# A change to a kernel

A Trainium2 kernel in raw Bass. Each change is traced through the code before it is run; then its result is given, and at the end why.

## The inputs

From the reference program:

~~~python
D_MODEL = 2048
BATCH = 1
SEQ = 256
DEPTH = 1
CHUNK = 64
N_META = 16
Q_BLOCK = 128
EPS = 1e-6
D_SSM = D_MODEL // 2
SSM_GROUP = 16
N_SSM_GROUPS = D_SSM // SSM_GROUP
SSM_STATE = 64
DT_MIN = 1e-3
DT_MAX = 1e-1
MLA_HEADS = 8
QK_NOPE = 128
QK_ROPE = 64
V_HEAD = 128
Q_LORA = 512
KV_LORA = 256
D_ATTN = MLA_HEADS * V_HEAD
ROPE_BASE = 10000.0
D_MIX = D_SSM + D_ATTN
D_IN = D_SSM + Q_LORA + KV_LORA + QK_ROPE
D_FF = 5504
CONV_W = 3
_first_inputs = first_inputs
_narrow_inputs = first_inputs
DEPTH_2 = 2
HEAD_DIM = 128
N_MIXERS = 4
HEADS_PER_MIXER = D_MODEL // HEAD_DIM // N_MIXERS
GROUP_WIDTH = HEADS_PER_MIXER * HEAD_DIM
MIX_WIDTH = N_MIXERS * GROUP_WIDTH
ROPE_THETA = 500000.0
ROPE_FRACTION = 4
NSA_KV_WIDTH = HEAD_DIM
NSA_CMP_BLOCK = 32
NSA_CMP_STRIDE = 16
NSA_CMP_HIDDEN = 256
NSA_SLC_BLOCK = 64
NSA_TOPK = 16
NSA_LOCAL_BLOCKS = 2
NSA_WINDOW = 512
DIFF_QK_DIM = HEAD_DIM // 2
D_FF_2 = 5632
CONV_WIDTH = 3
NEG_INF = -1e30
FORCE_SCORE = 1e9
def setup_inputs(seed=0):
    out = dict(first_inputs(seed))
    for name, value in second_inputs(seed + 1).items():
        if name != "x":
            out[name + "_2"] = value
    return out
def setup_inputs(seed=0):
    import zlib
    import numpy as np
    out = dict(_drawn_inputs(seed))
    spreads = {}
    factors = {'lam_re': 3.229,
     'norm_mix_pre_2': 8.0,
     'norm_mix_post_2': 8.0,
     'norm_mlp_pre_2': 8.0,
     'norm_mlp_post_2': 8.0,
     'nsa_pe_k_2': 8.0,
     'nsa_pe_v_2': 8.0,
     'nsa_cmp_k1_2': 8.0,
     'nsa_cmp_k2_2': 8.0,
     'nsa_cmp_v1_2': 8.0,
     'nsa_cmp_v2_2': 7.11,
     'fox_forget_bias_2': 8.0,
     'diff_lambda_2': 8.0,
     'diff_norm_2': 64.0,
     'mlp_conv_b_2': 28.234}
    for name, (base, spread) in spreads.items():
        noise = np.random.default_rng([zlib.crc32(name.encode()), seed]).standard_normal(out[name].shape)
        drawn = base * np.exp(spread * noise) if base else spread * noise
        out[name] = jnp.asarray(drawn.astype(out[name].dtype))
    for name, factor in factors.items():
        out[name] = (out[name] * factor).astype(out[name].dtype)
    return out
~~~

## The kernel

This version passes the check below. Parts that the changes do not touch are left out, as marked.

~~~python
import math
from contextlib import ExitStack
import concourse.bass as bass
import numpy as np
from concourse import mybir
F32 = mybir.dt.float32
F32R = mybir.dt.float32r
ALU = mybir.AluOpType
ACT = mybir.ActivationFunctionType
P = 128
D = 2048
DC = D // P
TILE = 2048
RAW = 4
EPS = 1e-6
NEG = -1e30
META, SEQ = 16, 256
# ... lines 18 to 37 left out
T2 = SEQ
# ... lines 39 to 42 left out
SCALE_DIFF = 64 ** -0.5
# ... lines 44 to 49 left out
N1 = sum(TILES1.values()) + 2 * sum(PASSES1) + DC * len(PASSES1)
# ... lines 51 to 56 left out
        at = [slots + h for h in range(halves)]
# ... lines 58 to 97 left out
    at = 0
# ... lines 99 to 109 left out
    for name, count, each in (("in", 15, 1), ("sums", 1, 1), ("q_b", 1, 4), ("sums", 1, 1), ("q_b", 2, 4), ("k_b", 1, 8), ("rstd_t", 1, 1),
                              ("rope", 1, 5), ("v_b", 1, 6)):
# ... lines 112 to 117 left out
TK = T1 - META + 2
def back_plan():
    plan, uses, banks = [], {}, 0
    for kind, count, each in (("glu", TILES1["glu"], 0), ("w_out", TILES1["w_out"], 2)):
# ... lines 122 to 125 left out
    at = 0
# ... lines 127 to 134 left out
PLAN1, USE1, USES1 = back_plan()
PLAN2, USE2, USES2 = mixer_plan()
N2 = len(PLAN2)
NM2 = PLAN2.index(("up", 0, TILE, [], None))
FIRST2 = (0, NM2)
# ... lines 140 to 152 left out
V2 = {}
# ... lines 154 to 157 left out
    V2[_name] = _at
# ... lines 159 to 187 left out
        self.issued = 0
        self.serial = 0
        self.stopped = False
    def at(self, name, shape, offset, dtype=F32):
        self.serial += 1
        return self.nc.alloc_sbuf_tensor_at(f"{name}_{self.serial}", shape, dtype, offset=self.base + offset)
R_RAW = 0
R_WHI = R_RAW + RAW * TILE * 4
R_X = R_WHI + RAW * TILE * 4
CH = T1 * 4
R_XN = R_X + 16 * CH
R_F = R_XN + 32 * CH
# ... lines 200 to 202 left out
R_V = R_C + (R_C_SIZE + 31) // 32 * 32
R_S = R_V + (max(NV1, NV2) * 4 + 31) // 32 * 32
R_END = 212864
def build(nc, ins, outs, dbg=None, upto=None):
    ctx = ExitStack()
    with ctx:
        b = Builder(nc, ctx)
        assert R_S + 24000 < R_END, (R_S, R_END)
        sem = lambda n: ctx.enter_context(nc.semaphore(n))
        w_loaded = [sem(f"w_loaded{s}") for s in range(RAW)]
        w_hi = sem("w_hi")
        w_lo = sem("w_lo")
        w_used = sem("w_used")
        bank_free = sem("bank_free")
        stream_sems = [*w_loaded, w_hi, w_lo, w_used, bank_free]
        raw = b.at("raw", [P, RAW, TILE], R_RAW)
        wboth = b.at("w_split", [P, 2, RAW, TILE], R_RAW, F32R)
        wlo, whi = wboth[:, 0, :, :], wboth[:, 1, :, :]
        eps = b.at("eps", [P, 1], R_END - 64)
        unused = b.at("unused", [P, 1], R_END - 32)
        G = [ctx.enter_context(nc.psum_tensor(f"gemm{s}", [P, 512], F32)) for s in range(RAW)]
        A = [ctx.enter_context(nc.psum_tensor(f"att{s}", [P, 512], F32)) for s in range(4)]
# ... lines 225 to 233 left out
            def sem(self, name):
                s = nc.alloc_semaphore(f"{self.name}_{name}")
                self.sems.append(s)
                return s
# ... lines 238 to 248 left out
        xT = b.at("xT", [P, DC, T1], R_X)
# ... lines 250 to 256 left out
        def cst(name, n):
            at = cur["map"][name]
            return c0[:, at:at + n] if at < HEAD else cur["c"][:, at - HEAD:at - HEAD + n]
        NB = TILES1["w_in"] + TILES1["q_b"] + TILES1["kv_b"]
        UB = USES0
# ... lines 262 to 291 left out
        rstd_t = b.at("rstd_kv_tok", [P, 4], R_V + NV1 * 4 + 24)
# ... lines 293 to 347 left out
        tail = slice(META, T1)
# ... lines 349 to 771 left out
                def hi(n):
                    act.wait_ge(w_loaded[slot(n)], 16 * (n // RAW + 1))
                    if n >= RAW:
                        act.wait_ge(w_used, n - (RAW - 1))
                    wide = TILE if n < NB else PLAN1[n - NB][2]
                    act.copy(whi[:, slot(n), 0:wide], raw[:, slot(n), 0:wide]).then_inc(w_hi, 1)
                def root(std, bank_, dim):
                    act.activation(std, bank_[:, 0:T1], ACT.Sqrt, bias=eps[:, 0:1], scale=1.0 / dim).then_inc(rooted, 1)
# ... lines 780 to 946 left out
                def lo(n):
                    wide = TILE if n < NB else PLAN1[n - NB][2]
                    dve.wait_ge(w_hi, n + 1)
                    dve.tensor_tensor(wlo[:, slot(n), 0:wide], raw[:, slot(n), 0:wide], whi[:, slot(n), 0:wide].bitcast(F32),
                                      ALU.subtract).then_inc(w_lo, 1)
# ... lines 952 to 1068 left out
                def low(dst, src, gain_, high):
                    return dve.scalar_tensor_tensor(out=dst, in0=src, scalar=gain_, in1=high.bitcast(F32), op0=ALU.mult, op1=ALU.subtract)
# ... lines 1071 to 1076 left out
                def invert(std, k):
                    dve.wait_ge(rooted, k)
                    return dve.reciprocal(std, std).then_inc(inverted, 1)
# ... lines 1080 to 1142 left out
                dve.tensor_copy(rstd_t[:, 0:3], bank(USE0["rstd_t", 0])[:, 0:3]).then_inc(bank_free, 1)
# ... lines 1144 to 1237 left out
        v2 = b.at("vec2", [P, NV2], R_V)
        R_XT, R_FT = R_XN + 2 * DC * T2 * 4, R_F + 2 * DC * T2 * 4
        by_token = b.at("by_token", [P, 4], R_XT + 992)
        root_t, nought = by_token[:, 0:2], by_token[:, 2:4]
        c2 = b.at("const2", [P, NC2 - HEAD], R_C + 4 * HEAD)
        xp1 = b.at("x_pair1", [P, 2, DC, TK], R_XN, F32R)
        fp1 = b.at("f_pair1", [P, 2, DC, T2], R_F, F32R)
        sq1 = b.at("sq1", [P, 4, TK], R_S + 4 * CH)
# ... lines 1246 to 1252 left out
        ac1 = b.at("acted1", [P, 2, T2], R_S + 21 * CH)
        hid1 = b.at("hidden1", [P, 2, T2], R_S + 23 * CH)
# ... lines 1255 to 1260 stand in the diff
        pass_of1 = lambda j: max(p for p in range(len(PASSES1)) if up_at1[p] <= j)
        last = len(PASSES1) - 1
# ... lines 1263 to 1273 stand in the diff
            gain = lambda name, c: v1[:, V1[name] + c:V1[name] + c + 1]
# ... lines 1275 to 1290 stand in the diff
            def _(pool):
                pool.wait_ge(x_squared, 1)
                for c in range(1, DC):
                    pool.wait_ge(x_squared, c + 1)
# ... lines 1295 to 1303 stand in the diff
                    pe.matmul(out, whi[:, slot(n), at:at + P], hi_, start=start, stop=False)
                    pe.matmul(out, whi[:, slot(n), at:at + P], lo_, start=False, stop=False)
                    return pe.matmul(out, wlo[:, slot(n), at:at + P], hi_, start=False, stop=stop)
# ... lines 1307 to 1312 left out
                def out_step(t, k):
# ... lines 1314 to 1323 stand in the diff
                for t in range(2):
                    pe.wait_ge(w_lo, NB + 5 + t)
                    pe.wait_ge(bank_free, UB + USE1["w_out", t] - 2)
# ... lines 1327 to 1347 left out
                for n in range(NB + 20, N1):
# ... lines 1349 to 1388 left out
                    elif c >= 2:
                        pe.wait_ge(w_hi, n + 1)
                        pe.wait_ge(bank_free, UB + use - 3)
                        for j in range(np_):
                            pair_high(use, n, j, fp1, every)
                        pe.wait_ge(w_lo, n + 1)
# ... lines 1395 to 1414 stand in the diff
                    act.wait_ge(w_loaded[slot(n)], 16 * (n // RAW + 1))
                    act.wait_ge(w_used, n - (RAW - 1))
                    act.copy(whi[:, slot(n), 0:wide_of(n)], raw[:, slot(n), 0:wide_of(n)]).then_inc(w_hi, 1)
                def root(std, bank_, after, count, dim, little=eps):
                    act.wait_ge(after, count)
                    act.activation(std, bank_[:, 0:TK], ACT.Sqrt, bias=little[:, 0:1], scale=1.0 / dim).then_inc(rooted, 1)
# ... lines 1421 to 1448 left out
                for n in range(NB + 20, N1):
# ... lines 1450 to 1455 left out
                    if kind == "up":
# ... lines 1457 to 1466 left out
                        else:
# ... lines 1468 to 1470 left out
                            act.activation(cg1[:, j % 2, :], ug[:, j % 2, TK - T2:TK], ACT.Identity, bias=gain("conv_b", j),
                                           scale=gain("conv2", j)).then_inc(ident, 1)
                    elif k // DC == last:
# ... lines 1474 to 1483 stand in the diff
                    dve.wait_ge(w_hi, n + 1)
                    dve.tensor_tensor(wlo[:, slot(n), 0:wide_of(n)], raw[:, slot(n), 0:wide_of(n)],
                                      whi[:, slot(n), 0:wide_of(n)].bitcast(F32), ALU.subtract).then_inc(w_lo, 1)
                def low(dst, src, gain_, high):
                    return dve.scalar_tensor_tensor(out=dst, in0=src, scalar=gain_, in1=high.bitcast(F32), op0=ALU.mult, op1=ALU.subtract)
# ... lines 1489 to 1491 left out
                def invert(std, count):
                    dve.wait_ge(rooted, count)
                    dve.reciprocal(std, std).then_inc(inverted, 1)
                def low_f(j):
# ... lines 1496 to 1501 stand in the diff
                    dve.wait_ge(w_used, NB + 5 + c)
                    dve.tensor_tensor(a, bank(use)[:, 0:TK], rstd_a[:, :], ALU.mult).then_inc(bank_free, 1)
                    dve.tensor_tensor(s, bank(use + 1)[:, 0:TK], rstd_s[:, :], ALU.mult).then_inc(bank_free, 1)
                    dve.wait_ge(bank_free, UB + use + 2)
# ... lines 1506 to 1531 left out
                for n in range(NB + 20, N1):
# ... lines 1533 to 1569 left out
                        continue
# ... lines 1571 to 1595 stand in the diff
        xp2 = b.at("x_pair2", [P, 2, DC, T2], R_XN, F32R)
        fp2 = b.at("f_pair2", [P, 2, DC, T2], R_F, F32R)
        xh2, xl2, fh2, fl2 = xp2[:, 0, :, :], xp2[:, 1, :, :], fp2[:, 0, :, :], fp2[:, 1, :, :]
        R_FL = R_F + DC * T2 * 4
        R_D = R_S
# ... lines 1601 to 1635 left out
        st = b.at("stats2", [P, 4, 4], R_XT)
        gates = b.at("gates", [P, 2, 12], R_XT + 64)
        flog = b.at("log_forget", [P, 4, 8], R_XT + 192)
        lamb = b.at("lambda", [P, 16], R_XT + 320)
        rstd_t = b.at("rstd_token", [P, 2], R_XT + 960)
        rstd_x = b.at("rstd_x", [P, T2], R_XT + 1024)
        sq_sum = b.at("squares", [P, T2], R_FT + 1024)
        sq = b.at("sq2", [P, 4, T2], R_S)
        sq_x = b.at("sq_x", [P, 8, T2], R_S + 8192)
        scaled_y = b.at("y_scaled", [P, 4, T2], R_S + 4096)
# ... lines 1646 to 1694 left out
        def layer(l):
# ... lines 1696 to 1716 left out
            with Phase(f"layer{l}") as ph:
# ... lines 1718 to 1733 left out
                gain = lambda name, c: v2[:, V2[name] + c:V2[name] + c + 1]
# ... lines 1735 to 1740 stand in the diff
                    for n in range(max(0, b.issued - n0), min(N2 + RAW, n_all - n0)):
                        if n == NM2 + 2 * F2 + 2 * DC + RAW:
                            sp.wait_ge(conv, 4 * F2)
                            sp.dma_start(v2[:, :], ins["vec2"][l + 1]).then_inc(v_loaded, 16)
                        wide = wide_of(n)
                        sp.wait_ge(w_used, n0 + n - (RAW - 1))
                        sp.dma_start(raw[:, slot(n), 0:wide], stream[n0 + n][:, 0:wide]).then_inc(w_loaded[slot(n)], 16)
                    b.issued = min(n0 + N2 + RAW, n_all)
                    sp.wait_ge(v_loaded, 16)
                @ph.block.gpsimd
# ... lines 1751 to 1759 stand in the diff
                    pool.memset(hidh[:, :, :].bitcast(F32), 0.0)
# ... lines 1761 to 1778 left out
                def _(pe):
                    def keep_warm(count, pairs):
                        both = A[3][:, :].rearrange("p (a t) -> p a t", a=2)
                        for _ in range(count):
                            pe.matmul(both, pairs[:, 0, 0, 0:P], pairs[:, :, 0, :], start=True, stop=True, skip_group_check=True)
                    def sum_y(e):
# ... lines 1785 to 1789 left out
                        for i in (DC - 2, DC - 1):
                            if i == DC - 1:
                                keep_warm(3, fp2)
                            pe.wait_ge(y_squared, DC * e + i + 1)
                            for h in range(2):
                                m = pe.matmul(A[0][:, h:h + 1], sq[:, i % 4, h * P:h * P + P], cst("ones", 1), start=False,
# ... lines 1796 to 1802 stand in the diff
                        pe.matmul(both, whi[:, slot(n), k * P:k * P + P], pairs[:, :, k, :], start=(k == 0), stop=False, skip_group_check=True)
                    def pair_low(use, n, k, nk, pairs):
                        return pe.matmul(bank(use)[:, 0:T2], wlo[:, slot(n), k * P:k * P + P], pairs[:, 0, k, :], start=False,
                                         stop=(k == nk - 1), skip_group_check=True)
# ... lines 1807 to 1819 stand in the diff
                            pe.wait_ge(bank_free, u0 + use + i - 3)
# ... lines 1821 to 1827 stand in the diff
                                    pe.matmul(out, whi[:, slot(n + i), at], xh2[:, c, :], start=(c == 0), stop=False)
                                    pe.matmul(out, whi[:, slot(n + i), at], xl2[:, c, :], start=False, stop=False)
                                    m = pe.matmul(out, wlo[:, slot(n + i), at], xh2[:, c, :], start=False, stop=(c == DC - 1))
                                else:
                                    pair_high(use + i, n + i, c, xp2)
                                    m = pair_low(use + i, n + i, c, DC, xp2)
                                if c == DC - 1:
                                    m.then_inc(w_used, 1)
                            if c:
                                sum_x(c - 1, e)
                        sum_x(DC - 1, e)
                    def turn_rstd():
# ... lines 1840 to 1842 left out
                        m.then_inc(r_turned, 1)
# ... lines 1844 to 1850 stand in the diff
                        if u == first_of[0]:
                            pe.wait_ge(bank_free, u0 + USE2["cmp2", 0] + 1)
# ... lines 1853 to 1878 left out
                    def stick(q):
# ... lines 1880 to 1896 left out
                        if 2 <= q < 6:
# ... lines 1898 to 1903 left out
                            pe.matmul(A[3][:, 128:256], v4b[:, 1, h * P:(h + 1) * P], zmask[:, h % 2, 256:STICK], start=False, stop=True,
                                      skip_group_check=True).then_inc(z_value, 1)
                    def side(z):
                        if z is None:
# ... lines 1908 to 1914 stand in the diff
                            scores(s)
# ... lines 1916 to 1928 left out
                    def turn_hidden(a, use):
                        pe.wait_ge(hidden, a + 1)
                        pe.wait_ge(bank_free, u0 + use - 3)
                        for hc in range(2):
                            for part in range(2):
                                m = pe.matmul(bank(use)[:, hc * CMPW:(hc + 1) * CMPW], hidq[:, 256 * part + hc * P:256 * part + (hc + 1) * P],
# ... lines 1935 to 1941 stand in the diff
                        high_first = (kind, k) == ("a", 2)
                        pe.wait_ge(w_hi if kind in ("up", "dn") or high_first else w_lo, n0 + n + 1)
# ... lines 1944 to 1984 left out
                        elif kind == "cmp":
# ... lines 1986 to 1992 stand in the diff
# ... lines 1993 to 2042 left out
                        elif kind == "dn":
# ... lines 2044 to 2067 left out
                                m.then_inc(w_used, 1)
# ... lines 2069 to 2075 stand in the diff
                    def hi(n):
                        if n0 + n >= n_all:
                            return
                        wide = wide_of(n)
                        act.wait_ge(w_loaded[slot(n)], 16 * ((n0 + n) // RAW + 1))
                        act.wait_ge(w_used, n0 + n - (RAW - 1))
                        act.copy(whi[:, slot(n), 0:wide], raw[:, slot(n), 0:wide]).then_inc(w_hi, 1)
# ... lines 2083 to 2165 left out
                    def root(std, sums, after, count):
                        act.wait_ge(after, count)
                        act.activation(std, sums, ACT.Sqrt, bias=eps[:, 0:1], scale=1.0 / D).then_inc(rooted, 1)
# ... lines 2169 to 2173 left out
                    def join(e):
                        if e == 0:
                            act.activation(root_t, A[0][:, 0:2], ACT.Sqrt, bias=eps[:, 0:1], scale=1.0 / D).then_inc(rooted, 1)
                        else:
                            root(root_t, A[0][:, 0:2], y_summed, 2)
                        hi(FIRST2[e] + 2)
                        pre = ("mix_pre", "mlp_pre")[e]
# ... lines 2181 to 2192 stand in the diff
                            act.wait_ge(conv, 2 * k)
# ... lines 2194 to 2208 left out
                    def high_f(j):
# ... lines 2210 to 2216 stand in the diff
                                hi(n + 4)
# ... lines 2218 to 2252 left out
                def _(dve):
                    def lo(n):
                        if n0 + n >= n_all:
                            return
                        wide = wide_of(n)
                        dve.wait_ge(w_hi, n0 + n + 1)
                        dve.tensor_tensor(wlo[:, slot(n), 0:wide], raw[:, slot(n), 0:wide],
                                          whi[:, slot(n), 0:wide].bitcast(F32), ALU.subtract).then_inc(w_lo, 1)
# ... lines 2261 to 2277 left out
                            dve.tensor_tensor(sel[:, :], cst("ident", CMPW)[0:2 * CMPW], cst("ident", 2 * CMPW)[0:2 * CMPW, CMPW:2 * CMPW], ALU.add)
# ... lines 2279 to 2414 left out
                            stick(q)
# ... lines 2416 to 2422 stand in the diff
                        at = slice(h * TILE // parts, (h + 1) * TILE // parts)
                        dve.wait_ge(w_hi, n0 + n + 1)
                        return dve.tensor_tensor(wlo[:, slot(n), at], raw[:, slot(n), at], whi[:, slot(n), at].bitcast(F32), ALU.subtract)
                    def invert(std, count):
# ... lines 2427 to 2443 stand in the diff
                            if c == 1:
                                low_x(0, e)
                            if c >= 3:
                                low_x(c - 2, e)
                        low_x(DC - 2, e)
# ... lines 2449 to 2455 stand in the diff
                        dve.tensor_tensor(fl2[:, at, :], hid[:, j % 2, :], fh2[:, at, :].bitcast(F32), ALU.subtract).then_inc(f_low, 1)
                    def up(n, k):
# ... lines 2458 to 2464 left out
                        dve.wait_ge(u_copied, k + 1)
# ... lines 2466 to 2472 stand in the diff
                        if k == 2:
# ... lines 2474 to 2488 left out
                    def gather(c, e):
                        if c >= 3:
                            dve.wait_ge(gathered, (DC - 3) * e + c - 2)
                        dve.wait_ge(y_squared, DC * e + c)
                        dve.tensor_tensor(sq_sum[:, :], sq_sum[:, :], sq[:, (c - 1) % 4, :], ALU.add).then_inc(gathered, 1)
# ... lines 2494 to 2507 left out
                    def evac(n, kind, k):
                        use = USE2[kind, k]
# ... lines 2510 to 2516 stand in the diff
                            elif k < 6:
# ... lines 2518 to 2521 left out
                        elif kind in ("b", "c", "d"):
# ... lines 2523 to 2527 left out
                            else:
# ... lines 2529 to 2535 stand in the diff
                            if kind == "bv":
# ... lines 2537 to 2548 left out
                    def split_hidden(a):
# ... lines 2550 to 2553 left out
                        dve.tensor_tensor(hidl[:, 2 * a:2 * a + 2, 0:CMPW], turned_, hidh[:, 2 * a:2 * a + 2, 0:CMPW].bitcast(F32),
                                          ALU.subtract).then_inc(hidden_lo, 1)
# ... lines 2556 to 2562 stand in the diff
                            continue
                        late = kind == "dn" and k >= len(PASSES2) * DC - 2
                        if n not in FIRST2 and n - 1 not in FIRST2 and not late and kind != "w2":
# ... lines 2566 to 2571 stand in the diff
                                lo(n + 2)
# ... lines 2573 to 2579 stand in the diff
                            side(z)
# ... lines 2581 to 2655 left out
def _cols(w, first, count, width=P, nk=DC):
# ... lines 2657 to 2690 left out
        tiles["at"] = [_pack(token, [j * P for j in range(k, min(k + 7, DC))], slice(0, TOKW)) for k in range(0, DC, 7)]
        values = lambda at: [_pack(w, [(4 * k + j) * P for j in range(4)], slice(at + 1024, at + 1536)) for k in range(4)]
        for kind, at in (("d", 4368), ("c", 2828), ("b", 1292)):
# ... lines 2694 to 2738 left out
    last = np.zeros_like(vec2[0])
# ... lines 2740 to 2762 left out
    eye, ones = np.eye(P, dtype=f), np.ones((P, P), f)
# ... lines 2764 to 2813 left out
~~~

## The check

Each version is built for the chip and then run in the instruction-level simulator with its race detector on. The run must end, and the outputs must be finite and agree with the reference within bounds. A version can fail by a data race, a semaphore race, a deadlock, NaN or inf, wrong values, a read of memory that it has not written, or a refusal by the build. The simulator fills memory that was never written with NaN and refuses most reads of bytes that still belong to an earlier tile.

## Change 1, to the kernel above

~~~diff
--- before.py
+++ after.py
@@ -1255,6 +1255,14 @@
         sq_sum1 = b.at("squares1", [P, T2], R_S + 25 * CH)
         sqx1 = b.at("squares_x1", [P, TK], R_S + 25 * CH)
         y2 = b.at("y2", [P, DC, T2], R_Y)
+        xp0 = b.at("x_pair0", [P, 2, DC, T2], R_XN, F32R)
+        both_gains = b.at("both_gains", [P, DC], R_FT)
+        sq_g = b.at("squares_gained", [P, 4, T2], R_S + 8 * CH)
+        sq_g_sum = b.at("squares_gained_sum", [P, T2], R_S + 12 * CH)
+        rstd_tok0 = b.at("rstd_token0", [P, 2], R_XT + 960)
+        eps_tok0 = b.at("eps_token0", [P, 2], R_FT + 64)
+        rstd_x0 = b.at("rstd_x0", [P, T2], R_XT + 1024)
+        by_post = b.at("by_post", [P, T2], R_S + 20480)
         U1 = UB + USES1
         F1 = sum(PASSES1)
         up_at1 = [sum(PASSES1[:p]) for p in range(len(PASSES1))]
@@ -1263,11 +1271,14 @@
         with Phase("back") as ph:
             (a_high, a_low, s_high, s_low, a_squared, a_added, a_summed, squared, summed, x_done,
              x_high, x_low, x_squared, x_summed, rooted, inverted, parted, u_copied, u_added, u_scaled, ident, conv, acted,
-             hid_done, f_high, f_low, halved, y_squared, gathered, y_summed, v_loaded, c_loaded, x_added) = (ph.sem(k) for k in (
+             hid_done, f_high, f_low, halved, y_squared, gathered, v_loaded, c_loaded, x_added, gains_made, n_high, n_low,
+             g_squared, g_gathered, t_summed, t_biased, t_rooted, t_inverted, t_spread, t_kept) = (ph.sem(k) for k in (
                  "a_high", "a_low", "s_high", "s_low", "a_squared", "a_added", "a_summed",
                  "squared", "summed", "x_done", "x_high", "x_low", "x_squared", "x_summed", "rooted", "inverted", "parted",
                  "u_copied", "u_added", "u_scaled", "ident", "conv", "acted", "hid_done", "f_high", "f_low", "halved",
-                 "y_squared", "gathered", "y_summed", "v_loaded", "c_loaded", "x_added"))
+                 "y_squared", "gathered", "v_loaded", "c_loaded", "x_added", "gains_made", "n_high", "n_low", "g_squared", "g_gathered",
+                 "t_summed", "t_biased", "t_rooted", "t_inverted", "t_spread", "t_kept"))
+            gain2 = lambda name, c: v2[:, V2[name] + c:V2[name] + c + 1]
             slot = lambda n: n % RAW
             bank = lambda use: G[(UB + use) % 4]
             wide_of = lambda n: PLAN1[n - NB][2] if n < N1 else PLAN2[n - N1][2]
@@ -1275,16 +1286,16 @@
             @ph.block.sync
             def _(sp):
                 clear_old(sp)
-                for n in range(b.issued, N1 + RAW):
+                for n in range(b.issued, N1 + RAW + 1):
                     if n == NB + 24 + RAW:
                         sp.dma_start(c2[:, :], ins["const2"][:, HEAD:NC2]).then_inc(c_loaded, 16)
-                    if n == N1 - DC + 2 + RAW:
+                    if n == N1 - DC + RAW:
                         sp.wait_ge(conv, 2 * F1)
                         sp.wait_ge(ident, F1)
                         sp.dma_start(v2[:, :], ins["vec2"][0]).then_inc(v_loaded, 16)
                     sp.wait_ge(w_used, n - (RAW - 1))
                     sp.dma_start(raw[:, slot(n), 0:wide_of(n)], stream[n][:, 0:wide_of(n)]).then_inc(w_loaded[slot(n)], 16)
-                b.issued = N1 + RAW
+                b.issued = N1 + RAW + 1
                 sp.wait_ge(v_loaded, 16)
                 sp.wait_ge(c_loaded, 16)
             @ph.block.gpsimd
@@ -1295,9 +1306,12 @@
                     if c >= 2:
                         pool.wait_ge(x_added, c - 1)
                     pool.tensor_tensor(sqx1[:, :], sqx1[:, :], sq1[:, c % 4, :], ALU.add).then_inc(x_added, 1)
-                for c in range(DC):
-                    pool.wait_ge(bank_free, UB + USE1["dn", DC * last + c] + 1)
-                    pool.memset(xT[:, c, tail], 0.0)
+                pool.wait_ge(g_squared, 1)
+                for c in range(1, DC):
+                    pool.wait_ge(g_squared, c + 1)
+                    if c >= 2:
+                        pool.wait_ge(g_gathered, c - 1)
+                    pool.tensor_tensor(sq_g_sum[:, :], sq_g_sum[:, :], sq_g[:, c % 4, :], ALU.add).then_inc(g_gathered, 1)
             @ph.block.tensor
             def _(pe):
                 def split_step(out, n, at, left, hi_, lo_, start, stop):
@@ -1314,10 +1328,6 @@
                     half = 1 if k < 8 else 0
                     out = bank(USE1["w_out", t] + half)[:, 0:TK]
                     return split_step(out, NB + 4 + t, k * P, None, op1[:, 0, k, :], op1[:, 1, k, :], k % 8 == 0, k % 8 == 7)
-                def keep_warm(count):
-                    for _ in range(count):
-                        pe.matmul(A[3][:, :].rearrange("p (a t) -> p a t", a=2), fp1[:, 0, 0, 0:P], fp1[:, :, 0, :], start=True, stop=True,
-                                  skip_group_check=True)
                 def sum_s(c):
                     pe.wait_ge(squared, c + 1)
                     pe.matmul(A[0][:, 0:TK], cst("ones", 128), sq1[:, c % 4, :], start=(c == 0), stop=(c == 7)).then_inc(summed, 1)
@@ -1395,20 +1405,38 @@
                         for j in range(np_):
                             m = pair_low(use, n, j, np_, fp1, every)
                         m.then_inc(w_used, 1)
-                    if p == last and c == DC - 1:
-                        pe.wait_ge(gathered, DC - 3)
-                        pe.matmul(A[0][:, 0:2], cst("ident", P), nought, start=True, stop=False, skip_group_check=True)
-                        for h in range(2):
-                            pe.matmul(A[0][:, h:h + 1], sq_sum1[:, h * P:h * P + P], cst("ones", 1), start=False, stop=False,
-                                      skip_group_check=True)
-                        for i in (DC - 2, DC - 1):
-                            if i == DC - 1:
-                                keep_warm(3)
-                            pe.wait_ge(y_squared, i + 1)
+                pe.wait_ge(w_hi, N1 + 1)
+                pe.wait_ge(bank_free, U1 + USE2["a", 0] - 3)
+                out = bank(USES1 + USE2["a", 0])[:, 0:T2]
+                for c in range(DC - 1):
+                    pe.wait_ge(n_low, c + 1)
+                    pe.matmul(out, whi[:, slot(N1), c * P:c * P + P], xp0[:, 0, c, :], start=(c == 0), stop=False)
+                    pe.matmul(out, whi[:, slot(N1), c * P:c * P + P], xp0[:, 1, c, :], start=False, stop=False)
+                pe.wait_ge(w_lo, N1 + 1)
+                for c in range(DC - 1):
+                    pe.matmul(out, wlo[:, slot(N1), c * P:c * P + P], xp0[:, 0, c, :], start=False, stop=False)
+                pe.wait_ge(n_low, DC)
+                split_step(out, N1, (DC - 1) * P, None, xp0[:, 0, DC - 1, :], xp0[:, 1, DC - 1, :], False, True).then_inc(w_used, 1)
+                pe.wait_ge(w_lo, N1 + 2)
+                pe.wait_ge(bank_free, U1 + USE2["a", 1] - 3)
+                out = bank(USES1 + USE2["a", 1])[:, 0:T2]
+                for c in range(DC):
+                    if c == 1:
+                        pe.wait_ge(gathered, DC - 1)
+                        pe.wait_ge(g_gathered, DC - 1)
+                        for i, squares in enumerate((sq_sum1, sq_g_sum)):
                             for h in range(2):
-                                m = pe.matmul(A[0][:, h:h + 1], sq1[:, i % 4, h * P:h * P + P], cst("ones", 1), start=False,
-                                              stop=(i == DC - 1), skip_group_check=True)
-                            m.then_inc(y_summed, 1)
+                                m = pe.matmul(A[0][:, 2 * i + h:2 * i + h + 1], squares[:, h * P:h * P + P], cst("ones", 1), start=True, stop=True)
+                        m.then_inc(t_summed, 1)
+                    if c == 12:
+                        pe.wait_ge(t_inverted, 2)
+                        for i, column in enumerate((rstd_tok0, root_t)):
+                            for h in range(2):
+                                m = pe.matmul(A[1 + i][:, h * P:h * P + P], column[:, h:h + 1].to_broadcast([P, P]), cst("ident", P),
+                                              start=True, stop=True)
+                            m.then_inc(t_spread, 1)
+                    m = split_step(out, N1 + 1, c * P, None, xp0[:, 0, c, :], xp0[:, 1, c, :], c == 0, c == DC - 1)
+                m.then_inc(w_used, 1)
             @ph.block.scalar
             def _(act):
                 def hi(n):
@@ -1474,10 +1502,27 @@
                         c = k % DC
                         if c == 0:
                             act.activation(unused[:, :], eps[:, :], ACT.Sqrt)
+                            act.wait_ge(gains_made, 1)
                         act.wait_ge(bank_free, UB + use + 1)
+                        act.activation(xp0[:, 0, c, :], xT[:, c, tail], ACT.Copy, scale=both_gains[:, c:c + 1]).then_inc(n_high, 1)
                         if c >= 5:
                             act.wait_ge(gathered, c - 4)
-                        act.activation(sq_sum1[:, :] if c == 0 else sq1[:, c % 4, 0:T2], y2[:, c, :], ACT.Square).then_inc(y_squared, 1)
+                            act.wait_ge(g_gathered, c - 4)
+                        act.activation(sq_sum1[:, :] if c == 0 else sq1[:, c % 4, 0:T2], xT[:, c, tail], ACT.Square).then_inc(y_squared, 1)
+                        act.activation(sq_g_sum[:, :] if c == 0 else sq_g[:, c % 4, :], xT[:, c, tail], ACT.Square,
+                                       scale=gain2("carry", c)).then_inc(g_squared, 1)
+                hi(N1 + 2)
+                act.wait_ge(t_summed, 1)
+                act.activation(root_t, A[0][:, 0:2], ACT.Sqrt, bias=eps[:, 0:1], scale=1.0 / D).then_inc(t_rooted, 1)
+                act.wait_ge(t_biased, 1)
+                for h in range(2):
+                    act.activation(rstd_tok0[:, h:h + 1], A[0][:, 2 + h:3 + h], ACT.Sqrt, bias=eps_tok0[:, h:h + 1],
+                                   scale=1.0 / D).then_inc(t_rooted, 1)
+                hi(N1 + 3)
+                act.wait_ge(t_spread, 1)
+                act.activation(rstd_x0[:, :], A[1][:, 0:T2], ACT.Copy).then_inc(t_kept, 1)
+                act.wait_ge(t_spread, 2)
+                act.activation(by_post[:, :], A[2][:, 0:T2], ACT.Copy).then_inc(t_kept, 1)
             @ph.block.vector
             def _(dve):
                 def lo(n):
@@ -1496,6 +1541,14 @@
                     dve.wait_ge(f_high, j + 1)
                     at = j - up_at1[pass_of1(j)]
                     dve.tensor_tensor(fp1[:, 1, at, :], hid1[:, j % 2, :], fp1[:, 0, at, :].bitcast(F32), ALU.subtract).then_inc(f_low, 1)
+                def next_low(c):
+                    dve.wait_ge(n_high, c + 1)
+                    low(xp0[:, 1, c, :], xT[:, c, tail], both_gains[:, c:c + 1], xp0[:, 0, c, :]).then_inc(n_low, 1)
+                def gather(c):
+                    dve.wait_ge(y_squared, c + 1)
+                    if c >= 2:
+                        dve.wait_ge(gathered, c - 1)
+                    dve.tensor_tensor(sq_sum1[:, :], sq_sum1[:, :], sq1[:, c % 4, 0:T2], ALU.add).then_inc(gathered, 1)
                 def out_evac(c):
                     use = USE1["w_out", c]
                     s, a = by_rms[:, 2 * (c % 2), :], by_rms[:, 2 * (c % 2) + 1, :]
@@ -1571,25 +1624,34 @@
                     p, c = divmod(k, DC)
                     if p < last or c < DC - 2:
                         lo(n + 2)
-                    x = xT[:, c, tail]
-                    y = x if p < last else y2[:, c, :]
+                    y = x = xT[:, c, tail]
                     if p == last and c == 0:
                         dve.memset(nought, 0.0)
+                        dve.wait_ge(v_loaded, 16)
+                        dve.tensor_tensor(both_gains[:, :], v2[:, V2["carry"]:V2["carry"] + DC], v2[:, V2["mix_pre"]:V2["mix_pre"] + DC],
+                                          ALU.mult).then_inc(gains_made, 1)
                     dve.wait_ge(w_used, n + 1)
                     dve.tensor_tensor(y, x, bank(use)[:, 0:T2], ALU.add).then_inc(halved, 1)
                     dve.wait_ge(halved, k + 1)
                     dve.tensor_tensor(y, y, bank(use)[:, T2:2 * T2], ALU.add).then_inc(bank_free, 1)
-                    if p == last and 2 <= c < DC - 1:
-                        if c >= 3:
-                            dve.wait_ge(gathered, c - 2)
-                        dve.wait_ge(y_squared, c)
-                        dve.tensor_tensor(sq_sum1[:, :], sq_sum1[:, :], sq1[:, (c - 1) % 4, 0:T2], ALU.add).then_inc(gathered, 1)
-                    if p == last and c == DC - 2:
-                        lo(n + 2)
-                    if p == last and c == DC - 1:
-                        dve.wait_ge(w_hi, n + 3)
-                        dve.tensor_tensor(wlo[:, slot(n + 2), 0:TILE // 2], raw[:, slot(n + 2), 0:TILE // 2],
-                                          whi[:, slot(n + 2), 0:TILE // 2].bitcast(F32), ALU.subtract)
+                    if p == last:
+                        if 1 <= c < DC - 1:
+                            next_low(c - 1)
+                        if c >= 2:
+                            gather(c - 1)
+                        if c == DC - 2:
+                            lo(n + 2)
+                            next_low(c)
+                next_low(DC - 1)
+                lo(N1 + 1)
+                gather(DC - 1)
+                lo(N1 + 2)
+                dve.wait_ge(t_rooted, 1)
+                dve.tensor_scalar(eps_tok0[:, :], A[0][:, 0:2], EPS / D, EPS * EPS, ALU.mult, ALU.add).then_inc(t_biased, 1)
+                dve.reciprocal(root_t, root_t).then_inc(t_inverted, 1)
+                dve.wait_ge(t_rooted, 3)
+                dve.reciprocal(rstd_tok0[:, :], rstd_tok0[:, :]).then_inc(t_inverted, 1)
+                lo(N1 + 3)
         cur.update(c=c2, map=C2)
         X = lambda i: (xT[:, i, META:T1] if isinstance(i, int)
                        else xT[:, bass.ds(i, 1), META:T1].rearrange("p o t -> p (o t)"))
@@ -1735,6 +1797,8 @@
                 up_at = [sum(PASSES2[:p]) for p in range(len(PASSES2))]
                 pass_of = lambda j: max(p for p in range(len(PASSES2)) if up_at[p] <= j)
                 F2 = sum(PASSES2)
+                JOINS = (0, 1) if l else (1,)
+                nth = JOINS.index
                 @ph.block.sync
                 def _(sp):
                     clear_old(sp)
@@ -1751,9 +1815,10 @@
                 def _(pool):
                     def join(e):
                         for c in range(1, DC):
-                            pool.wait_ge(scaled, DC * e + c + 1)
+                            pool.wait_ge(scaled, DC * nth(e) + c + 1)
                             pool.tensor_tensor(X(c), X(c), scaled_y[:, c % 4, :], ALU.add).then_inc(joined, 1)
-                    join(0)
+                    if 0 in JOINS:
+                        join(0)
                     pool.memset(kvc[:, :, T2:T1], 0.0)
                     for a in range(2):
                         pool.memset(tbp[a][:, 1024:BW].bitcast(F32), 0.0)
@@ -1796,7 +1861,7 @@
                                               stop=(i == DC - 1), skip_group_check=True)
                             m.then_inc(y_summed, 1)
                     def sum_x(c, e):
-                        pe.wait_ge(x_squared, DC * e + c + 1)
+                        pe.wait_ge(x_squared, DC * nth(e) + c + 1)
                         pe.matmul(A[1][:, 0:T2], cst("ones", 128), sq_x[:, c % 8, :], start=(c == 0), stop=(c == DC - 1)).then_inc(x_summed, 1)
                     def pair_high(use, n, k, pairs):
                         both = bank(use)[:, :].rearrange("p (a t) -> p a t", a=2)
@@ -1807,13 +1872,12 @@
                     def join(e):
                         n = FIRST2[e]
                         use = USE2[PLAN2[n][:2]]
-                        ready = fp1 if (l, e) == (0, 0) else fp2
-                        keep_warm(2, ready)
-                        pe.wait_ge(inverted, 2 * e + 1)
+                        keep_warm(2, fp2)
+                        pe.wait_ge(inverted, 2 * nth(e) + 1)
                         for i in range(2):
                             m = pe.matmul(A[2][:, i * P:i * P + P], root_t[:, i:i + 1].to_broadcast([P, P]), cst("ident", P), start=True, stop=True)
                         m.then_inc(spread, 1)
-                        keep_warm(8, ready)
+                        keep_warm(8, fp2)
                         for i in range(2):
                             if i == 0:
                                 pe.wait_ge(w_lo, n0 + n + 1)
@@ -1821,7 +1885,7 @@
                         for c in range(DC):
                             if c == 12:
                                 pe.wait_ge(w_lo, n0 + n + 2)
-                            pe.wait_ge(x_low, DC * e + c + 1)
+                            pe.wait_ge(x_low, DC * nth(e) + c + 1)
                             for i in range(2):
                                 if e == 0:
                                     out, at = bank(use + i)[:, 0:T2], slice(c * P, (c + 1) * P)
@@ -1844,7 +1908,8 @@
                     def scores(u):
                         x = units[u]
                         if u == first_of[3]:
-                            pe.wait_ge(rooted, 2)
+                            if 0 in JOINS:
+                                pe.wait_ge(rooted, 2)
                             pe.wait_ge(lm, 3)
                             pe.wait_ge(bank_free, u0 + USE2["dv", 0] + 2)
                             pe.wait_ge(halves, 2)
@@ -1908,7 +1973,8 @@
                             return
                         if z == 10:
                             pe.wait_ge(lm, 1)
-                            pe.wait_ge(rooted, 2)
+                            if 0 in JOINS:
+                                pe.wait_ge(rooted, 2)
                             pe.matmul(A[1][:, 0:2], cst("ones", 128), lamb[:, 0:2], start=True, stop=True).then_inc(lm, 1)
                         s = z - Z_UNIT
                         if 0 <= s < U:
@@ -1935,7 +2001,7 @@
                                               sel[:, :], start=(part == 0), stop=(part == 1))
                         m.then_inc(hidden_t, 1)
                     for n, (kind, k, wide, mid, end) in enumerate(PLAN2):
-                        if n in FIRST2:
+                        if n in FIRST2 and FIRST2.index(n) in JOINS:
                             join(FIRST2.index(n))
                         if n in FIRST2 or n - 1 in FIRST2:
                             continue
@@ -1986,7 +2052,7 @@
                             a, q = divmod(k, 4)
                             if q == 0:
                                 pe.wait_ge(low, a + 1)
-                            if k == 4:
+                            if k == 4 and 0 in JOINS:
                                 pe.wait_ge(r_turned, 2)
                             both = A[2 + a][:, :].rearrange("p (a t) -> p a t", a=2)
                             for j in range(8):
@@ -2069,7 +2135,7 @@
                             if p == len(PASSES2) - 1 and c == DC - 1:
                                 sum_y(1)
                         side(end)
-                        if n == 3:
+                        if n == 3 and 0 in JOINS:
                             turn_rstd()
                 @ph.block.scalar
                 def _(act):
@@ -2181,12 +2247,12 @@
                         for c in range(DC):
                             if c == 12:
                                 hi(FIRST2[e] + 3)
-                            act.wait_ge(joined, DC * e + c + 1)
+                            act.wait_ge(joined, DC * nth(e) + c + 1)
                             act.activation(xh2[:, c, :], X(c), ACT.Copy, scale=gain(pre, c)).then_inc(x_high, 1)
                             if c >= 8:
-                                act.wait_ge(x_summed, DC * e + c - 7)
+                                act.wait_ge(x_summed, DC * nth(e) + c - 7)
                             act.activation(sq_x[:, c % 8, :], X(c), ACT.Square).then_inc(x_squared, 1)
-                        root(rstd_x[:, :], A[1][:, 0:T2], x_summed, DC * e + DC)
+                        root(rstd_x[:, :], A[1][:, 0:T2], x_summed, DC * nth(e) + DC)
                     def up(n, k):
                         j, odd = divmod(k, 2)
                         if odd:
@@ -2210,7 +2276,7 @@
                         act.wait_ge(hid_done, j + 1)
                         act.activation(fh2[:, j - up_at[pass_of(j)], :], hid[:, j % 2, :], ACT.Copy).then_inc(f_high, 1)
                     for n, (kind, k, wide, mid, end) in enumerate(PLAN2):
-                        if n in FIRST2:
+                        if n in FIRST2 and FIRST2.index(n) in JOINS:
                             join(FIRST2.index(n))
                             if kind == "up":
                                 act.activation(unused[:, :], eps[:, :], ACT.Gelu_apprx_tanh)
@@ -2416,7 +2482,7 @@
                     def scaled_out(dst, out, scale):
                         return dve.scalar_tensor_tensor(out=dst, in0=out, scalar=scale, in1=rstd_x[:, :], op0=ALU.mult, op1=ALU.mult)
                     def low_x(c, e):
-                        dve.wait_ge(x_high, DC * e + c + 1)
+                        dve.wait_ge(x_high, DC * nth(e) + c + 1)
                         dve.scalar_tensor_tensor(out=xl2[:, c, :], in0=X(c), scalar=gain(("mix_pre", "mlp_pre")[e], c),
                                                  in1=xh2[:, c, :].bitcast(F32), op0=ALU.mult, op1=ALU.subtract).then_inc(x_low, 1)
                     def split_part(n, h, parts):
@@ -2427,17 +2493,17 @@
                         dve.wait_ge(rooted, count)
                         dve.reciprocal(std, std).then_inc(inverted, 1)
                     def join(e):
-                        invert(root_t, 2 * e + 1)
+                        invert(root_t, 2 * nth(e) + 1)
                         split_part(FIRST2[e] + 1, 2, 4)
-                        dve.wait_ge(spread, e + 1)
+                        dve.wait_ge(spread, nth(e) + 1)
                         post = ("carry", "mix_post")[e]
                         for c in range(DC):
-                            if DC * e + c >= 4:
-                                dve.wait_ge(joined, DC * e + c - 3)
+                            if DC * nth(e) + c >= 4:
+                                dve.wait_ge(joined, DC * nth(e) + c - 3)
                             dve.scalar_tensor_tensor(out=scaled_y[:, c % 4, :], in0=y2[:, c, :], scalar=gain(post, c), in1=A[2][:, 0:T2],
                                                      op0=ALU.mult, op1=ALU.mult).then_inc(scaled, 1)
                             if c == 0:
-                                dve.wait_ge(scaled, DC * e + 1)
+                                dve.wait_ge(scaled, DC * nth(e) + 1)
                                 dve.tensor_tensor(X(0), X(0), scaled_y[:, 0, :], ALU.add).then_inc(joined, 1)
                             if c == 7:
                                 split_part(FIRST2[e] + 1, 3, 4).then_inc(w_lo, 1)
@@ -2449,7 +2515,7 @@
                         low_x(DC - 1, e)
                         lo(FIRST2[e] + 2)
                         lo(FIRST2[e] + 3)
-                        invert(rstd_x[:, :], 2 * e + 2)
+                        invert(rstd_x[:, :], 2 * nth(e) + 2)
                     def low_f(j):
                         dve.wait_ge(f_high, j + 1)
                         at = j - up_at[pass_of(j)]
@@ -2466,7 +2532,7 @@
                         dve.tensor_tensor(u, bank(use)[:, 0:T2], u, ALU.add).then_inc(bank_free, 1)
                         dve.wait_ge(bank_free, u0 + use + 1)
                         if k == 0:
-                            dve.wait_ge(inverted, 4)
+                            dve.wait_ge(inverted, 2 * nth(1) + 2)
                         dve.tensor_tensor(u, u, rstd_x[:, :], ALU.mult).then_inc(u_scaled, 1)
                         if not odd and j not in up_at:
                             low_f(j - 1)
@@ -2510,7 +2576,7 @@
                         dve.wait_ge(w_used, n0 + n + 1)
                         out = bank(use)[:, 0:T2]
                         if kind == "a":
-                            if k == 0:
+                            if k == 0 and 0 in JOINS:
                                 dve.wait_ge(inverted, 2)
                             if k < 2:
                                 m = dve.tensor_tensor(kvc[:, k, 0:T2], out, rstd_x[:, :], ALU.mult)
@@ -2529,7 +2595,8 @@
                                 m = dve.tensor_tensor(k4[:, k - 4, :], out, rstd_x[:, :], ALU.mult)
                             m.then_inc(bank_free, 1)
                         elif kind == "at" and k == 2:
-                            dve.wait_ge(r_turned, 2)
+                            if 0 in JOINS:
+                                dve.wait_ge(r_turned, 2)
                             for e in range(2):
                                 dve.tensor_scalar(tok[:, e, :], bank(use + e)[:, 0:TOKW], rstd_t[:, e:e + 1], None, ALU.mult).then_inc(bank_free, 1)
                         elif kind in ("bv", "cv", "dv") and k == 3:
@@ -2556,7 +2623,7 @@
                         dve.wait_ge(bank_free, u0 + USE2["turn", a])
                         dve.sem_inc(bank_free, 1)
                     for n, (kind, k, wide, mid, end) in enumerate(PLAN2):
-                        if n in FIRST2:
+                        if n in FIRST2 and FIRST2.index(n) in JOINS:
                             join(FIRST2.index(n))
                         if kind == "up":
                             up(n, k)
@@ -2566,6 +2633,10 @@
                             if len(mid) == 2:
                                 side(mid[0])
                             lo(n + 2)
+                        if 0 not in JOINS and 2 <= n < 10:
+                            for c in (2 * n - 4, 2 * n - 3):
+                                dve.scalar_tensor_tensor(out=X(c), in0=X(c), scalar=gain("carry", c), in1=by_post[:, :],
+                                                         op0=ALU.mult, op1=ALU.mult)
                         if kind == "dn":
                             down(n, k)
                             if late and n < N2 - 1:
@@ -2573,7 +2644,7 @@
                             elif late and n0 + N2 < n_all:
                                 split_part(n + 2, 0, 2)
                             continue
-                        if n == 4:
+                        if n == 4 and 0 in JOINS:
                             dve.wait_ge(r_turned, 1)
                             dve.tensor_copy(rstd_t[:, :], A[3][:, 0:2]).then_inc(r_turned, 1)
                         for z in mid[-1:]:
~~~

### Trace

1. Hunks in order.
 - Allocations: `xp0` at R_XN, `both_gains` at R_FT, `sq_g` at R_S+8*CH, `sq_g_sum` at R_S+12*CH, `rstd_tok0` at R_XT+960, `eps_tok0` at R_FT+64, `rstd_x0` at R_XT+1024, `by_post` at R_S+20480.
 - Back semaphores: `y_summed` goes, eleven names come. `gain2` is added.
 - sync: one more tile, and the `vec2` load moves two tiles earlier.
 - gpsimd: the memset of xT goes, and a sum into `sq_g_sum` comes.
 - tensor: `keep_warm` and the `y_summed` sums go. Tiles N1 and N1+1 are multiplied here, with A[0], A[1], A[2] for the statistics.
 - scalar and vector: high and low parts of `xp0`, squares, roots, reciprocals, tiles up to N1+3.
 - Layer: `JOINS`, `nth`, guards on `rooted`, `inverted`, `r_turned`, and an in-place scaling of X(c) at n = 2..9.

2. Arithmetic. The old join made X = y·carry·r on a zeroed xT, with r = 1/sqrt(S/D+eps). The mixer input was X·mix_pre, scaled later by 1/sqrt(r²·Sg/D+eps), where Sg is the sum of (y·carry)². The new input lacks r, so its factor must be r/sqrt(r²Sg/D+eps) = 1/sqrt(Sg/D + eps/r²). The term eps/r² is eps·S/D + eps². `dve.tensor_scalar(eps_tok0[:, :], A[0][:, 0:2], EPS / D, EPS * EPS, ALU.mult, ALU.add)` gives exactly that. Values agree.

3. Space. xp0 is 2·16·256·4 = 32768 bytes and ends at R_XT. The three statistics there are 960..968, 992..1008 (`by_token`) and 1024..2048, and R_F = R_XN + 32·1088 = R_XT + 2048, taking CH as 1088 from T1 = 272. `fp1` ends at R_FT, so `both_gains` (64 bytes) and `eps_tok0` miss it. `sq1` ends at 4·1088+4128 = 8480, below 8704. `sq_g` ends at 12800, below 13056. `xp1` overlaps xp0, but the first xp0 write waits on `bank_free` of the last pass's dn 0, which follows DVE's `w_used` wait, which follows every up matmul.

4. vec2 load. Could it overwrite v1 too early, or block? At n = N1-16+4, tiles through N1-13 are issued, and the last up tile is N1-17. The wait `conv, 2 * F1` and `ident, F1` needs no tile beyond the two-tile lookahead, N1-15. DVE waits `v_loaded` 16 at c = 0, then makes `gains_made`; Act waits it before reading `both_gains` and `gain2`. Closed.

5. Last pass, by hand.
 - c=0: DVE adds twice into xT, `bank_free`+1. Act writes xp0 high 0, `sq_sum1`, `sq_g_sum`.
 - c=1: DVE runs `next_low(0)`. c=2: `next_low(1)`, `gather(1)`, gathered = 1.
 - c=5: Act reuses slot 1 after `gathered`≥1 and `g_gathered`≥1. Slot 0 is first used at c=4, since c=0 went to the sums.
 - c=14: `next_low(13)`, `gather(13)`, `lo(N1)`, `next_low(14)`. c=15: `gather(14)`. Then `next_low(15)`, `lo(N1+1)`, `gather(15)`.
 Lows number 16 and gathers 15, matching `n_low, DC` and `gathered, DC - 1`. Pool makes 15 `g_gathered`. Before `next_low(c-1)` Act needs at most gathered c-6, already c-2. No cycle.

6. Does `hi(N1+1)` exist in the back phase, its loop line being left out? The removed code waited `w_hi, n + 3` = N1+2 at n = N1-1, so it does. `hi(N1+2)` needs `w_used` N1-1, and `hi(N1+3)` needs N1. The sync loop reaches N1+4, where it waits `w_used` N1+1, given by PE's tile N1. raw shares bytes with wlo in slot N1, and that wait covers the read.

7. PE on tile N1: high products for 15 chunks, low-weight products for 15, then `split_step` for chunk 15 with stop. start is set once. Bank wait U1-3 frees the bank used four uses before. Tile N1+1 waits `w_lo` N1+2 from `lo(N1+1)`. At c=1 four one-column matmuls go to A[0], each start and stop. The Trainium skill (PSUM page) says first_mm clears bits, not data, over the bank; no column is accumulated further, so the earlier columns keep their sums.

8. Statistics chain, the suspected deadlock. PE gives `t_summed` 1. Act roots `root_t`, t_rooted 1. DVE reads A[0] only after that, t_biased 1. Act then roots two columns, t_rooted 3. DVE inverts, t_inverted 2. PE at c=12 spreads to A[1] and A[2]. Before its statistics DVE has `lo(N1+2)`, which needs only `hi(N1+2)`, issued on Act before `t_summed`. Act's `hi(N1+3)` needs w_used N1, already given. A[0] is never read by Act and DVE at once. Act reads A[1] after `t_spread` 1 while PE writes A[2], another bank. Every wait is met.

9. Phase edge. `t_kept` has no waiter, so who orders `rstd_x0`, `by_post` and `rstd_tok0` for layer 0? The Phase body is left out. The old code carried an unsignalled `pool.memset(xT...)` across the same edge, read there by another engine; this shows that the edge orders completed writes. The layer's `rstd_x` and `rstd_t` have the same addresses as the new names.

10. Layer 0 starts with 5 tiles issued, `w_hi` and `w_lo` at N1+4, `w_used` at N1+2. PE skips n = 0 and 1. DVE's `lo(n + 2)` is skipped there too and resumes with lo(4). The counts equal those after the old join(0).

11. Join counts with l=0, e=1: nth = 0. `rooted` 1 and 2, `inverted` 1 and 2, `spread` 1, `scaled`, `joined`, `x_high`, `x_low`, `x_squared` to 16; `up` waits inverted 2. With l=1, nth(e) = e and nothing moves. `y_summed, 2` in join(1) counts `sum_y(0)`'s two increments, untouched by JOINS. The `r_turned` waits are guarded at all three printed consumers. Unprinted waits cannot be judged.

12. X scaling: n=2 takes c = 0, 1; n=9 takes c = 14, 15, each once. The next printed readers are in join(1): DVE itself, and Pool after `scaled` from the same DVE queue, many completed waits later. `v2` is reloaded only after the mixer. The mixer reads xp2, not X.

13. `by_post` must live from the back phase to n=9. Its bytes 20480..21504 lie above `sq_x`, which ends at 16384. Pool's `memset` calls on `tbp` and `hidh` now start at once in layer 0, and their addresses are left out, as are the other layer buffers over R_S. No printed line puts a writer there.

14. Weighing. No printed line fails. The riskiest new access is DVE's read of `by_post` at n = 2..9. Its writer is Act's copy after `t_spread` 2, ordered by the phase edge; its freedom from other buffers rests on unprinted addresses. The `rstd_x0` read at n=0 closes by the same edge. The forecast is that the version passes, with the residual risk in the left-out layout and waits.

Verdict before the run: it passes the check (chance of passing: 77 in 100).

### Result

The version read memory that it had not written, or went out of bounds.

~~~text
RuntimeError: Attempt to read data for sbuf tensor rstd_x_141_13188 (id: 146) accessed memory that's potentially conflicting with
  - rstd_x0_98_3934 (line 193, 
~~~

## Trying a fix

The message refuses a read through `rstd_x_141`. The name and the number 141 fit the layer's `b.at("rstd_x", [P, T2], R_XT + 1024)`. Line 193 is the allocation line in `at`, common to every such tensor. The list of conflicting tensors is cut after `rstd_x0_98_3934`, the back phase's own `rstd_x0`. In layer 0 `join(0)` no longer runs, so nothing has written the layer's tensor before its first evacuation. Change 1 writes those bytes through `rstd_x0` instead. Equal addresses and the phase edge order the data, but the bytes still belong to another tile. The old `ready = fp1` choice respected this rule. The same slip affects `xp0` read as `xp2`, and `rstd_tok0` read as `rstd_t`. A repair must let writer and reader use one tensor. Binding the three later names to the existing tensors supplies that for every layer.

~~~diff
--- before.py
+++ after.py
@@ -1656,5 +1656,5 @@
         X = lambda i: (xT[:, i, META:T1] if isinstance(i, int)
                        else xT[:, bass.ds(i, 1), META:T1].rearrange("p o t -> p (o t)"))
-        xp2 = b.at("x_pair2", [P, 2, DC, T2], R_XN, F32R)
+        xp2 = xp0
         fp2 = b.at("f_pair2", [P, 2, DC, T2], R_F, F32R)
         xh2, xl2, fh2, fl2 = xp2[:, 0, :, :], xp2[:, 1, :, :], fp2[:, 0, :, :], fp2[:, 1, :, :]
@@ -1700,6 +1700,6 @@
         flog = b.at("log_forget", [P, 4, 8], R_XT + 192)
         lamb = b.at("lambda", [P, 16], R_XT + 320)
-        rstd_t = b.at("rstd_token", [P, 2], R_XT + 960)
-        rstd_x = b.at("rstd_x", [P, T2], R_XT + 1024)
+        rstd_t = rstd_tok0
+        rstd_x = rstd_x0
         sq_sum = b.at("squares", [P, T2], R_FT + 1024)
         sq = b.at("sq2", [P, 4, T2], R_S)
~~~

The three pairs agree in address, shape and dtype, so no byte or count moves, and layer 0 now reads each value through the tensor that the back phase wrote. Later layers rewrite the same tensors, as `root_t` and `y2` already do. The remaining risk is a second fault that the first hid: a left-out layer buffer over `by_post`, or a left-out wait on a count that `join(0)` used to supply. A pass is more likely than not. Chance of passing: 73 in 100.

The patched version passed the check.

The run confirms that sharing the three tensors lets this version pass; it was not run on a chip. No run tested the three bindings one at a time, so those for `xp2` and `rstd_t` are not proven to have been needed. The printed part of the message names `rstd_x0`. Instructions, waits and addresses stay the same, so the patch only quiets the check and gives up nothing of the change.

## Why change 1 failed

The deciding rule, from the check's text, is that the simulator refuses most reads of bytes that still belong to an earlier tile, whatever the order of the accesses. Before the change, `join(0)` protected these lines in every layer, because it wrote the root and the split input through the layer's own tensors. A chip would read the same bytes at the same addresses, so only the checker objects (chip not run).

The trace in hindsight. Step 9 met the place and closed it wrongly: "The layer's `rstd_x` and `rstd_t` have the same addresses as the new names." Equal addresses were taken as enough, and step 14 repeated this with "closes by the same edge"; its "No printed line fails" was false. A phase edge orders accesses. It does not hand bytes to another tensor.

The printed code was enough to see this: `at` makes a fresh tensor at each call, and DVE's "a" evacuation reads `rstd_x` with `join(0)` skipped.

Step 12's "The mixer reads xp2, not X" passed over a likely second instance: no printed line in layer 0 writes `xp2` before the mixer reads it. The message does not show that read, and the matmuls that make it from tile n = 2 on are left out.

To carry over. When a change moves a buffer's producer into an earlier phase and skips the old producer, check that every later reader uses the handle that was written; a second allocation at the same offset is another tensor to this simulator, even where the bytes and the ordering are right.
